# A change to a kernel

A Trainium2 kernel in raw Bass. Each change is traced through the code before it is run; then its result is given, and at the end why.

## The inputs

From the reference program:

~~~python
D_MODEL = 1024
BATCH = 1
SEQ = 1024
DEPTH = 1
CHUNK = 64
Q_BLOCK = 128
MIX_WIDTH = D_MODEL
MLA_HEADS = 4
QK_NOPE_DIM = 128
QK_ROPE_DIM = 64
V_HEAD_DIM = 128
Q_LORA_RANK = 256
KV_LORA_RANK = 128
MLA_WIDTH = MLA_HEADS * V_HEAD_DIM
POOL_WIDTH = MIX_WIDTH - MLA_WIDTH
POOL_WINDOWS = (2, 4, 8, 16)
POOL_GROUPS = len(POOL_WINDOWS)
POOL_GROUP_DIM = POOL_WIDTH // POOL_GROUPS
IN_COLS = Q_LORA_RANK + KV_LORA_RANK + QK_ROPE_DIM + POOL_WIDTH
D_FF = ((8 * D_MODEL + 3 * 256 - 1) // (3 * 256)) * 256
ROPE_THETA = 10000.0
EPS = 1e-6
SM_SCALE = (QK_NOPE_DIM + QK_ROPE_DIM) ** -0.5
N_MOD = 6
kernel_name = "hybrid_mla_pool_adaln_block"
_drawn_inputs = setup_inputs
def setup_inputs(seed: int = 0) -> dict:
    key = jax.random.key(seed)
    ks = jax.random.split(key, 24)
    f32 = jnp.float32
    nrm = lambda k, shape, s: jax.random.normal(k, shape, f32) * s
    gain = lambda k, shape: 1.0 + 0.05 * jax.random.normal(k, shape, f32)
    x = jax.random.normal(ks[0], (BATCH, SEQ, D_MODEL), f32)
    c = jax.random.normal(ks[1], (BATCH, D_MODEL), f32)
    offset = jax.random.randint(ks[2], (BATCH, 1), 0, 8192, dtype=jnp.int32)
    positions = offset + jnp.arange(SEQ, dtype=jnp.int32)[None, :]
    return {
        "x": x,
        "c": c,
        "positions": positions,
        "w_ada": nrm(ks[3], (DEPTH, D_MODEL, N_MOD * D_MODEL), 0.5 * D_MODEL ** -0.5),
        "b_ada": nrm(ks[4], (DEPTH, N_MOD * D_MODEL), 0.02),
        "g_mix": gain(ks[5], (DEPTH, D_MODEL)),
        "w_in": nrm(ks[6], (DEPTH, D_MODEL, IN_COLS), D_MODEL ** -0.5),
        "g_q": gain(ks[7], (DEPTH, Q_LORA_RANK)),
        "g_kv": gain(ks[8], (DEPTH, KV_LORA_RANK)),
        "w_uq": nrm(ks[9], (DEPTH, Q_LORA_RANK, MLA_HEADS, QK_NOPE_DIM + QK_ROPE_DIM), Q_LORA_RANK ** -0.5),
        "w_uk": nrm(ks[10], (DEPTH, KV_LORA_RANK, MLA_HEADS, QK_NOPE_DIM), KV_LORA_RANK ** -0.5),
        "w_uv": nrm(ks[11], (DEPTH, KV_LORA_RANK, MLA_HEADS, V_HEAD_DIM), KV_LORA_RANK ** -0.5),
        "w_pool": nrm(ks[12], (DEPTH, POOL_GROUPS, POOL_GROUP_DIM, POOL_GROUP_DIM), POOL_GROUP_DIM ** -0.5),
        "pool_scale": gain(ks[13], (DEPTH, POOL_WIDTH)),
        "w_o": nrm(ks[14], (DEPTH, MIX_WIDTH, D_MODEL), MIX_WIDTH ** -0.5),
        "g_ffn": gain(ks[15], (DEPTH, D_MODEL)),
        "w_gate": nrm(ks[16], (DEPTH, D_MODEL, D_FF), D_MODEL ** -0.5),
        "w_up": nrm(ks[17], (DEPTH, D_MODEL, D_FF), D_MODEL ** -0.5),
        "w_down": nrm(ks[18], (DEPTH, D_FF, D_MODEL), D_FF ** -0.5),
        "g_final": gain(ks[19], (D_MODEL,)),
    }
def setup_inputs(seed=0):
    import zlib
    import numpy as np
    out = dict(_drawn_inputs(seed))
    spreads = {}
    factors = {'g_mix': 5.294,
     'g_q': 8.0,
     'g_kv': 8.0,
     'w_uk': 2.846,
     'pool_scale': 5.703,
     'g_ffn': 3.862}
    for name, (base, spread) in spreads.items():
        noise = np.random.default_rng([zlib.crc32(name.encode()), seed]).standard_normal(out[name].shape)
        drawn = base * np.exp(spread * noise) if base else spread * noise
        out[name] = __import__('jax').numpy.asarray(drawn.astype(out[name].dtype))
    for name, factor in factors.items():
        out[name] = (out[name] * factor).astype(out[name].dtype)
    return out
~~~

## The kernel

This version passes the check below. Parts that the changes do not touch are left out, as marked.

~~~python
from contextlib import ExitStack
import numpy as np
import concourse.bass as bass
from concourse import mybir
ALU = mybir.AluOpType
ACT = mybir.ActivationFunctionType
AX = mybir.AxisListType
F32 = mybir.dt.float32
F32R = mybir.dt.float32r
BF16 = mybir.dt.bfloat16
I32 = mybir.dt.int32
P = 128
SEQ = 1024
D = 1024
KT = D // P
NT = SEQ // P
HALF = 512
HEADS = 4
NOPE = 128
ROPE = 64
RH = ROPE // 2
QR = 256
LAT = 128
VD = 128
TM = QR + LAT + ROPE
TMW = TM + ROPE
CHUNK = 64
GROUPS = 4
PADW = 16
DFF = 2816
FT = DFF // P
NC = FT // 2
EPS = 1e-6
SCALE = float((NOPE + ROPE) ** -0.5)
MASKED = -float(2.0 ** 100)
HI, LO = 0, 1
PASSES = ((HI, LO), (HI, HI), (LO, HI))
RSQRT_MAGIC = float(0x5F3759DF)
ROUND_MAGIC = float(3 * 2 ** 22)
N_ROWS = 48 + 8 + 8 + 4
ROW_MIX, ROW_FFN, ROW_POOL = 48, 56, 64
KB = 1024
def two_pi_parts():
    rest, parts = 2 * np.pi, []
    for _ in range(4):
        e = int(np.floor(np.log2(rest))) - 6
        part = float(np.floor(rest / 2.0 ** e) * 2.0 ** e)
        parts.append(part)
        rest -= part
    return parts + [float(np.float32(rest))]
def hybrid_block(nc, x, c, positions, w_ada, b_ada, g_mix, w_in, g_q, g_kv, w_uq, w_uk, w_uv,
# ... lines 52 to 55 left out
    nc.alloc_sbuf_tensor("arena", [P, (229344 - base) // 4], F32)
    def at(name, kb, shape, dt=F32):
        return nc.alloc_sbuf_tensor_at(name, shape, dt, offset=base + int(kb * KB))
    def sem(name):
        return enter(nc.semaphore(name))
    X = at("X", 0, [P, NT, D])
    PT = at("PT", 0, [P, 2, NT, HEADS, P], F32R)
    U = at("U", 0, [P, GROUPS, PADW + SEQ])
    UR = at("UR", 0, [P, GROUPS, PADW + SEQ], F32R)
    WIN = at("WIN", 16.25, [P, 2, PADW + SEQ])
    ropeK = at("ropeK", 16.25, [P, 2, NT, 2, RH])
    ropeQ = at("ropeQ", 16.25, [P, 2, HEADS, 2, RH])
    QRD = at("QRD", 18.25, [P, 2, HEADS, 2, ROPE])
    WP = at("WP", 24.5, [P, 2, GROUPS, P], F32R)
    WPraw = at("WPraw", 26.5, [P, GROUPS, P])
    HT = at("HT", 32, [P, 2, KT, SEQ], F32R)
    HTf = at("HTf", 64, [P, KT, SEQ])
    ADA0 = at("ADA0", 32, [P, 4, 4, HALF])
    QRAW = at("QRAW", 32, [P, NT, HEADS, ROPE])
    QN = at("QN", 40, [P, 2, 2, HALF], F32R)
    POOLHI = at("POOLHI", 64, [P, GROUPS, SEQ], F32R)
    QS = at("QS", 64, [P, HEADS, SEQ], F32R)
    WTM = at("WTM", 96, [P, 2, KT, TM], F32R)
    WTMraw = at("WTMraw", 110, [P, KT, TM])
    LT = at("LT", 96, [P, 3, 2, SEQ], F32R)
    PR = at("PR", 96, [P, HEADS, SEQ])
    WUV = at("WUV", 120, [P, 2, HEADS, VD], F32R)
    WUVraw = at("WUVraw", 122, [P, HEADS, VD])
    WU = at("WU", 124, [P, 2, 2, KT, P], F32R)
    WUraw = at("WUraw", 124, [P, 2, 2, KT, P])
    ADAS = at("ADAS", 124, [P, 4, 4, HALF])
# ... lines 87 to 89 left out
    WUQ = at("WUQ", 140, [P, 2, 2, HEADS, NOPE + ROPE], F32R)
    WUQraw = at("WUQraw", 146, [P, 2, HEADS, NOPE + ROPE])
    WUK = at("WUK", 152, [P, 2, HEADS, LAT], F32R)
    WUKraw = at("WUKraw", 152, [P, HEADS, NOPE])
    TMO = at("TMO", 156, [P, NT, TMW])
    JUNK = at("JUNK", 188, [P, SEQ])
    ACC = at("ACC", 172, [P, 2, HALF])
    OL = at("OL", 172, [P, 2, HALF], F32R)
    CKV = at("CKV", 176, [P, 2, NT, LAT], F32R)
    KRT = at("KRT", 184, [P, 2, SEQ], F32R)
    COS = at("COS", 192, [P, NT, RH])
    SIN = at("SIN", 193, [P, NT, RH])
    GQ = at("GQ", 194, [P, QR])
    GKV = at("GKV", 195, [P, LAT])
    ROWS = at("ROWS", 195.5, [P, P])
    ANG = at("ANG", 176, [P, NT, RH])
    TURN = at("TURN", 177, [P, NT, RH])
    SHALF = at("SHALF", 178, [P, NT, RH])
    SQUART = at("SQUART", 179, [P, NT, RH])
    SHROW = at("SHROW", 180, [P, 2, HALF])
# ... lines 110 to 119 left out
    WOraw = [[WO0raw[:, k, :] for k in range(KT)], [WO1raw[k][:] for k in range(KT)]]
    MIX = [at("MIX0", 164, [P, HALF]), at("MIX1", 168, [P, HALF])]
    JUNK2 = at("JUNK2", 180, [P, SEQ])
    XN = at("XN", 184, [P, 2, D])
    ADA2 = at("ADA2", 180, [P, 2, 4, HALF])
    ACTS = at("ACTS", 96, [P, 4, 2, SEQ], F32R)
    WGU = at("WGU", 128, [P, 2, 2, 2, KT, P], F32R)
    WGUraw = at("WGUraw", 128, [P, 2, 2, 2, KT, P])
    WD = at("WD", 160, [P, 2, 2, D], F32R)
# ... lines 129 to 131 left out
    HID = at("HID", 176, [P, 2, HALF])
    IDENT = at("IDENT", 196, [P, P])
    ONES = at("ONES", 196.5, [P, P])
    MASKQ = at("MASKQ", 197, [P, P], BF16)
    MASKK = at("MASKK", 197.25, [P, P], BF16)
    o = 197.5
    def small(name, n, dt=F32):
        nonlocal o
        t = at(name, o, [P, n], dt)
        o += (4 * n + 31) // 32 * 32 / KB
        return t
    COLS = small("COLS", N_ROWS)
    MOD = small("MOD", 32)
    G1 = small("G1", KT)
    G2 = small("G2", KT)
    CT = small("CT", KT)
    CS = small("CS", KT)
    POSI = small("POSI", NT, I32)
    POSF = small("POSF", NT)
    FREQ = small("FREQ", RH)
    INV = small("INV", 16)
    SS = small("SS", 16)
    VAR = small("VAR", 16)
    RS = small("RS", 16)
    RT = small("RT", 16)
    RI = small("RI", 16, I32)
    VHALF = small("VHALF", 1)
    NEGM = small("NEGM", 32)
    SUM = small("SUM", 32)
    RSUM = small("RSUM", 32)
# ... lines 162 to 168 left out
    PS = enter(nc.psum_tensor("PS", [P, 8, HALF], F32))
    names = """c_in rows_in pos_in freq_in gq_in gkv_in gt_in wp_in wuv_in wuq_in wuk_in gfin_in out_done
        pool_const  act_silu ang_ready sin_ready trig_ready dve_step pool_step
        ss1 rs1 xn1 t1 gt_zero acc_done sh1_rows sh1_out sh1_sum colsum modcols gt_ready rowsT
        hmod h_hi h_ready wtm_hi wtm_ready tm_done tm_out tm_norm kr_ready ckv_hi ckv_ready
        wu_hi wu_ready u_done u_out windowed pooled lt_T lt_hi lt_lo pool_hi pool_lo wp_hi wp_ready pm_done pm_y pm_hi pm_lo
        wuq_hi wuq_ready wukT wuk_hi wuk_ready wuv_hi wuv_ready
        qr_done qr_raw qr_rot qr_dup qr_T qr_hi qr_lo qn_done qn_hi qn_lo ql_done ql_hi ql_lo
        s_done negmax exp_done p_norm p_T pt_hi pt_lo pv_done ol_hi ol_lo op_done y_hi y_lo
        wo_hi wo_ready mix_done mix_gated x_new ss2 rs2 xn2 t2 ev2 h2_hi h2_ready
        wgu_hi wgu_ready wd_fold wd_hi wd_ready gu_half silu hid act_hi act_ready
        d_bank d_free ss3 rs3 fin""".split()
    S = {n: sem(n) for n in names}
    x_in = [sem(f"x_in{t}") for t in range(NT)]
    sc1_in = [sem(f"sc1_in{i}") for i in range(4)]
# ... lines 184 to 187 left out
    wo_in = [sem(f"wo_in{i}") for i in range(4)]
# ... lines 189 to 197 left out
    wo_d = w_o.rearrange("l (k p) n -> p (l k) n", p=P)
    wuq_d = w_uq.rearrange("l (k p) h d -> p (l k) h d", p=P)
    DVE_CHUNKS = (2, 3, 4, 5, 6, 7, 8, 9, 10, 11)
    N_PIECES = 2 * len(DVE_CHUNKS)
    def ada_piece(j):
        if j < 4:
            return ADA0[:, j], sc1_in[j], 16
        ring = ADA1 if j < 8 else ADA2
        return ring[:, j % 2], ada_in[j % 2], 16 * ((j - 4) // 2 + 1)
    def ada_source(ch, kh):
        return ada_d[:, 4 * kh:4 * kh + 4, ch * HALF:(ch + 1) * HALF]
    def flat(ap):
        return ap.rearrange("p a b -> p (a b)")
    def tok(t):
        return slice(t * P, (t + 1) * P)
    def half(i):
        return slice(i * HALF, (i + 1) * HALF)
    BLOCKS = list(range(NT - 1, -1, -1))
    UNITS = [(n_, h, j0) for n_ in range(NT) for h in range(HEADS) for j0 in range(0, BLOCKS[n_] + 1, 4)]
    def units(n_, h):
        return [(q, j0, min(4, BLOCKS[n_] + 1 - j0)) for q, (a, b, j0) in enumerate(UNITS) if (a, b) == (n_, h)]
    def units_done(n_, h):
        return units(n_, h)[-1][0] + 1
    def steps(n_):
        if n_ == 0:
            return [("S", h) for h in range(HEADS)]
        if BLOCKS[n_ - 1] >= 4:
            return [(what, h) for h in range(HEADS) for what in "TS"]
        return [("T", 0), ("T", 1), ("S", 0), ("T", 2), ("T", 3), ("S", 1), ("S", 2), ("S", 3)]
    GORDER = list(range(GROUPS - 1, -1, -1))
    WO1_ORDER = (0, 4, 1, 5, 2, 6, 3, 7)
    block = enter(nc.Block())
    @block.sync
    def _(sp):
        def load_ada(j):
            buf, s, _ = ada_piece(j)
            if j == 4:
                sp.wait_ge(S["sh1_rows"], 1)
            elif j == 8:
                sp.wait_ge(S["op_done"], NT)
            elif j == 16:
                sp.wait_ge(S["t2"], NT)
            if j >= 4:
                sp.wait_ge(S["acc_done"], j - 1)
            sp.dma_start(buf, ada_source(DVE_CHUNKS[j // 2], j % 2)).then_inc(s, 16)
        sp.dma_start(CT[:], c.rearrange("b (p t) -> p (b t)", t=KT)).then_inc(S["c_in"], 16)
        def load_sh1(j):
            sp.dma_start(ADAS[:, j], ada_source(j // 2, j % 2)).then_inc(sh1_in[j], 16)
        def load_x(t):
            sp.dma_start(X[:, t, :], x_d[t]).then_inc(x_in[t], 16)
        load_sh1(0)
# ... lines 249 to 270 left out
        def load_wu(i):
            g = GORDER[i]
            sp.dma_start(WUraw[:, i % 2, LO], win_d[:, :, TM + g * P:TM + (g + 1) * P]).then_inc(wu_in[i % 2], 16)
# ... lines 274 to 287 left out
        for i in (2, 3):
            sp.wait_ge(S["u_done"], 2 * (i - 1))
            load_wu(i)
        sp.wait_ge(S["ql_done"], 8)
        for i in range(4):
            sp.dma_start(WO0raw[:, 2 * i:2 * i + 2, :], wo_d[:, 2 * i:2 * i + 2, half(0)]).then_inc(wo_in[i], 16)
        for n_, tiles in ((4, (7, 6, 3, 2)), (NT, (5, 4, 1, 0))):
            sp.wait_ge(S["pv_done"], n_)
            for t in tiles:
                load_x(t)
        load_ada(8)
        load_ada(9)
        for k in WO1_ORDER:
            sp.dma_start(WOraw[1][k], wo_d[:, k, half(1)]).then_inc(wo_in[k % 4], 16)
        for j in range(10, 16):
            load_ada(j)
        def load_wgu(f, s):
            sp.dma_start(WGUraw[:, s, LO, 0], gate_d[:, :, bass.ds(f * P, P)]).then_inc(wgu_in[s], 16)
            sp.dma_start(WGUraw[:, s, LO, 1], up_d[:, :, bass.ds(f * P, P)]).then_inc(wgu_in[s], 16)
        def load_wd(i, buf=WDraw):
            sp.dma_start(buf[:], down_d[:, bass.ds(2 * i, 2), :]).then_inc(wd_in, 16)
# ... lines 309 to 314 left out
        def chunk_loads(i):
            for s in range(2):
                sp.wait_ge(S["gu_half"], 4 * i + s + 3)
                load_wgu(2 * i + 2 + s, s)
            if not isinstance(i, int) or i > 0:
                sp.wait_ge(S["d_bank"], 16 * i)
                load_wd(i)
# ... lines 322 to 336 left out
    def _(pool):
        n = 0
        def then(ins):
            nonlocal n
            n += 1
            ins.then_inc(S["pool_step"], 1)
            pool.wait_ge(S["pool_step"], n)
        then(pool.memset(IDENT[:], 0.0))
        then(pool.affine_select(out=IDENT[:], in_=IDENT[:], compare_op=ALU.not_equal, fill=1.0, base=0,
                                pattern=[[-1, P]], channel_multiplier=1))
# ... lines 347 to 362 left out
        def wu_hi(g):
            pool.wait_ge(wu_in[g % 2], 16 * (g // 2 + 1))
            pool.tensor_scalar(flat(WU[:, g % 2, HI]), flat(WUraw[:, g % 2, LO]), 1.0, 0.0, ALU.mult, ALU.add).then_inc(S["wu_hi"], 1)
        wu_hi(0)
        wu_hi(1)
# ... lines 368 to 376 left out
        def twice(ap):
            return ap.rearrange("p t (o d) -> p t o d", o=1).broadcast_to([P, NT, 2, RH])
# ... lines 379 to 428 left out
        def x_add(m, c_, t):
            pool.wait_ge(S["mix_gated"], m + 1)
            if c_ == 0:
                pool.wait_ge(x_in[t], 32)
            pool.tensor_tensor(X[:, t, half(c_)], X[:, t, half(c_)], MIX[m % 2][:], ALU.add).then_inc(S["x_new"], 1)
        for m, t in enumerate(BLOCKS):
            x_add(m, 0, t)
        def h2_hi(t):
            pool.wait_ge(S["ev2"], t + 1)
            pool.tensor_scalar(HT[:, HI, :, tok(t)], HTf[:, :, tok(t)], 1.0, 0.0, ALU.mult, ALU.add).then_inc(S["h2_hi"], 1)
        def wd_fold(i, buf=WDraw):
            pool.wait_ge(wd_in, 16 * i + 16)
            for r in range(2):
                ins = pool.tensor_tensor(buf[:, r], buf[:, r], GT2[:], ALU.mult)
            ins.then_inc(S["wd_fold"], 1)
# ... lines 444 to 456 left out
    def _(act):
# ... lines 458 to 462 left out
        def squares1(t):
            act.wait_ge(x_in[t], 16)
            act.activation(JUNK[:], X[:, t, :], ACT.Square, accum_out=SS[:, t:t + 1]).then_inc(S["ss1"], 1)
            act.wait_ge(S["ss1"], t + 1)
        def modulate1(t):
            act.wait_ge(S["t1"], t + 1)
            act.wait_ge(S["modcols"], 1)
            for k in range(KT):
                last = act.activation(HTf[:, k, tok(t)], PS[:, 2 * (t % 2) + k // 4, (k % 4) * P:(k % 4 + 1) * P],
                                      ACT.Identity, scale=G1[:, k:k + 1], bias=MOD[:, k:k + 1])
            last.then_inc(S["hmod"], 1)
        def tm_out(t):
            act.wait_ge(S["tm_done"], t + 1)
            b = 4 + t % 2
            act.activation(TMO[:, t, 0:TM], PS[:, b, 0:TM], ACT.Copy)
            act.activation(JUNK2[:, 0:QR], PS[:, b, 0:QR], ACT.Square, accum_out=SS[:, t:t + 1])
            act.activation(JUNK2[:, QR:QR + LAT], PS[:, b, QR:QR + LAT], ACT.Square,
                           accum_out=SS[:, 8 + t:9 + t]).then_inc(S["tm_out"], 1)
            act.wait_ge(S["tm_out"], t + 1)
# ... lines 482 to 494 left out
        def u_out(i):
            g = GORDER[i]
            for hf in range(2):
                act.wait_ge(S["u_done"], 2 * i + hf + 1)
                act.activation(U[:, g, PADW + hf * HALF:PADW + (hf + 1) * HALF], PS[:, hf, :], ACT.Copy).then_inc(S["u_out"], 1)
        def lt_hi(t):
            act.wait_ge(S["lt_T"], t + 1)
            b = 2 + t % 2
            act.activation(LT[:, :, HI, tok(t)], PS[:, b, 0:3 * P].rearrange("p (k n) -> p k n", k=3), ACT.Copy)
            act.activation(KRT[:, HI, tok(t)], PS[:, b, 3 * P:], ACT.Copy).then_inc(S["lt_hi"], 1)
        def pooled_hi(i):
            g = GORDER[i]
            act.wait_ge(S["pooled"], i + 1)
            act.wait_ge(S["u_done"], 2 * GROUPS)
            act.activation(POOLHI[:, g], U[:, g, PADW:], ACT.Copy).then_inc(S["pool_hi"], 1)
        u_out(0)
        u_out(1)
# ... lines 512 to 516 left out
        act.wait_ge(S["wukT"], 1)
        act.activation(WUK[:, HI].rearrange("p h c -> p (h c)"), PS[:, 4, :], ACT.Copy).then_inc(S["wuk_hi"], 1)
        u_out(3)
        for i, t in enumerate(BLOCKS):
            act.wait_ge(S["qr_done"], i + 1)
            act.activation(QRAW[:, t].rearrange("p h d -> p (h d)"), PS[:, 2 + i % 2, 0:HEADS * ROPE], ACT.Copy).then_inc(S["qr_raw"], 1)
        for i in range(GROUPS):
            pooled_hi(i)
        def pm_y(m):
            g, hf = GORDER[m // 2], m % 2
            act.wait_ge(S["pm_done"], m + 1)
            act.activation(HTf[:, 4 + g, half(hf)], PS[:, m % 2, :], ACT.Copy,
                           scale=COLS[:, ROW_POOL + g:ROW_POOL + g + 1]).then_inc(S["pm_y"], 1)
        def ql_hi(i):
            hf, h = 1 - i // 4, i % 4
            act.wait_ge(S["ql_done"], i + 1)
            act.activation(QLhi[:, h, half(hf)], PS[:, 6 + i % 2, :], ACT.Copy).then_inc(S["ql_hi"], 1)
        def qr_twice(i):
            act.wait_ge(S["qr_rot"], i + 1)
            act.activation(QRD[:, i % 2, :, 1], QRD[:, i % 2, :, 0], ACT.Copy).then_inc(S["qr_dup"], 1)
        for m in range(8):
            pm_y(m)
            if m in (3, 5):
                qr_twice((m - 3) // 2)
        for i, t in enumerate(BLOCKS):
            act.wait_ge(S["qn_done"], i + 1)
            if i >= 2:
                act.wait_ge(S["ql_done"], i - 1)
            act.activation(QN[:, i % 2, HI], PS[:, 4 + i % 2, :], ACT.Copy).then_inc(S["qn_hi"], 1)
            if i >= 1:
                ql_hi(i - 1)
            g, hf = GORDER[i // 2], i % 2
            act.wait_ge(S["pm_y"], 8)
            act.activation(HT[:, HI, 4 + g, half(hf)], HTf[:, 4 + g, half(hf)], ACT.Copy).then_inc(S["pm_hi"], 1)
            act.wait_ge(S["qr_T"], i + 1)
            act.activation(QS[:, :, tok(t)], PS[:, 2 + i % 2, :].rearrange("p (h n) -> p h n", h=HEADS), ACT.Copy).then_inc(S["qr_hi"], 1)
            if i < NT - 2:
                qr_twice(i + 2)
        ql_hi(7)
        def softmax_exp(n_, b, h):
            m = 4 * n_ + h
            act.wait_ge(S["negmax"], m + 1)
            if n_ >= 1:
                act.wait_ge(S["p_T"], units_done(n_ - 1, h))
            sl = 2 * (h % 2)
            act.activation(PR[:, h, 0:(b + 1) * P], flat(PS[:, sl:sl + 2, :])[:, 0:(b + 1) * P], ACT.Exp,
                           scale=SCALE, bias=NEGM[:, m:m + 1], accum_out=SUM[:, m:m + 1]).then_inc(S["exp_done"], 1)
        def turned_hi(n_, h):
            for q, j0, nj in units(n_, h):
                act.wait_ge(S["p_T"], q + 1)
                if h == 0 and n_ >= 1:
                    act.wait_ge(S["pv_done"], n_)
                act.activation(PT[:, HI, j0:j0 + nj, h, :],
                               PS[:, 4 + q % 2, 0:nj * P].rearrange("p (j n) -> p j n", j=nj), ACT.Copy).then_inc(S["pt_hi"], 1)
        def latent_hi(n_):
            act.wait_ge(S["pv_done"], n_ + 1)
            if n_ >= 1:
                act.wait_ge(S["op_done"], n_)
            act.activation(OL[:, HI], PS[:, 6, :], ACT.Copy).then_inc(S["ol_hi"], 1)
        def out_hi(n_):
            act.wait_ge(S["op_done"], n_ + 1)
            act.activation(HT[:, HI, 0:HEADS, tok(BLOCKS[n_])], PS[:, 7, :].rearrange("p (h n) -> p h n", h=HEADS),
                           ACT.Copy).then_inc(S["y_hi"], 1)
        for n_, b in enumerate(BLOCKS):
            for what, h in steps(n_):
                if what == "T":
                    turned_hi(n_ - 1, h)
                else:
                    softmax_exp(n_, b, h)
            if n_ >= 2:
                out_hi(n_ - 2)
            if n_ >= 1:
                latent_hi(n_ - 1)
        for h in range(HEADS):
            turned_hi(NT - 1, h)
        out_hi(NT - 2)
        latent_hi(NT - 1)
        out_hi(NT - 1)
        act.wait_ge(S["op_done"], NT)
        for k in WO1_ORDER:
            act.wait_ge(wo_in[k % 4], 48)
            act.activation(WOhi[1][k], WOraw[1][k], ACT.Copy).then_inc(S["wo_hi"], 1)
        def squares2(t):
            act.wait_ge(S["x_new"], NT + t + 1)
            if t == 0:
                act.wait_ge(S["acc_done"], 16)
            act.activation(JUNK2[:], X[:, t, :], ACT.Square, accum_out=SS2[:, t:t + 1]).then_inc(S["ss2"], 1)
            act.wait_ge(S["ss2"], t + 1)
        def modulate2(t):
            act.wait_ge(S["t2"], t + 1)
            act.wait_ge(S["modcols"], 2)
            for k in range(KT):
                bank = 4 + 2 * (t % 2) + k // 4
                last = act.activation(HTf[:, k, tok(t)], PS[:, bank, (k % 4) * P:(k % 4 + 1) * P], ACT.Identity,
                                      scale=G2[:, k:k + 1], bias=MOD[:, 16 + k:17 + k])
            last.then_inc(S["ev2"], 1)
        def wgu_hi(i, s):
            act.wait_ge(wgu_in[s], 32 * i + 32)
            act.activation(WGU[:, s, HI].rearrange("p a k n -> p (a k n)"),
                           WGUraw[:, s, LO].rearrange("p a k n -> p (a k n)"), ACT.Copy).then_inc(S["wgu_hi"], 1)
        def wd_hi(i, rows=WD, raw=WDraw):
            act.wait_ge(S["wd_fold"], i + 1)
            act.activation(flat(rows[:, HI]), flat(raw[:]), ACT.Copy).then_inc(S["wd_hi"], 1)
        for t in range(NT):
            squares2(t)
# ... lines 622 to 626 left out
        modulate2(NT - 1)
        def chunk_act(i, par, more=True):
            first = isinstance(i, int) and i == 0
            if not first:
                wgu_hi(i, 1)
            for hf in range(2):
                for s in range(2):
# ... lines 634 to 638 left out
                    act.wait_ge(S["hid"], m + 1)
                    act.activation(ACTS[:, 2 * par + s, HI, half(hf)], HID[:, s], ACT.Copy).then_inc(S["act_hi"], 1)
                    if hf == 1 and s == 0:
                        if not first:
# ... lines 643 to 657 left out
    def _(dve):
        n = 0
        def then(ins):
            nonlocal n
            n += 1
            ins.then_inc(S["dve_step"], 1)
            dve.wait_ge(S["dve_step"], n)
# ... lines 665 to 683 left out
        def accumulate(j):
            buf, s, v = ada_piece(j)
            o_, kh = divmod(j, 2)
            ch = DVE_CHUNKS[o_]
            dve.wait_ge(s, v)
            gate_sum = ch in (4, 5, 10, 11)
            if gate_sum:
                dve.wait_ge(S["gt_in"], 32)
                acc = (GT1 if ch < 6 else GT2)[:, half(ch % 2)]
            else:
                acc = ACC[:, ch % 2]
                if kh == 0 and o_ >= 2:
                    dve.wait_ge(S["colsum"], o_ - 1)
            for t in range(4):
                cs = CS[:, 4 * kh + t:4 * kh + t + 1]
                if not gate_sum and kh == 0 and t == 0:
                    ins = dve.tensor_scalar(acc, buf[:, t, :], cs, None, ALU.mult)
                else:
                    ins = dve.scalar_tensor_tensor(acc, buf[:, t, :], cs, acc, ALU.mult, ALU.add)
                if t < 3:
                    then(ins)
            ins.then_inc(S["acc_done"], 1)
            dve.wait_ge(S["acc_done"], j + 1)
        def xn1(t):
            dve.tensor_scalar(X[:, t, :], X[:, t, :], RS[:, t:t + 1], None, ALU.mult).then_inc(S["xn1"], 1)
        def lo(out_, full, hi, ready):
            dve.tensor_tensor(out_, full, hi.bitcast(F32), ALU.subtract).then_inc(ready, 1)
# ... lines 711 to 729 left out
        def roots1(t0):
            dve.wait_ge(S["ss1"], t0 + 2)
            inverse_root(RS[:, t0:t0 + 2], SS[:, t0:t0 + 2], 2, D, S["rs1"])
            dve.wait_ge(S["rs1"], t0 // 2 + 1)
            xn1(t0)
            xn1(t0 + 1)
        def h_lo(t):
            dve.wait_ge(S["h_hi"], t + 1)
            lo(HT[:, LO, :, tok(t)], HTf[:, :, tok(t)], HT[:, HI, :, tok(t)], S["h_ready"])
# ... lines 739 to 753 left out
        def wu_lo(g):
            dve.wait_ge(S["wu_hi"], g + 1)
            lo(flat(WU[:, g % 2, LO]), flat(WUraw[:, g % 2, LO]), flat(WU[:, g % 2, HI]), S["wu_ready"])
        def gate(n_):
            dve.wait_ge(S["colsum"], (3, 4, 9, 10)[n_])
            gt = GT1 if n_ < 2 else GT2
            dve.tensor_copy(gt[:, half(n_ % 2)], PS[:, 6 + n_ % 2 if n_ < 2 else 4 + n_ % 2, :]).then_inc(S["gt_ready"], 1)
# ... lines 761 to 787 left out
        def lt_lo(t):
            dve.wait_ge(S["lt_hi"], t + 1)
            b = 2 + t % 2
            dve.tensor_tensor(LT[:, :, LO, tok(t)], PS[:, b, 0:3 * P].rearrange("p (k n) -> p k n", k=3),
                              LT[:, :, HI, tok(t)].bitcast(F32), ALU.subtract)
            lo(KRT[:, LO, tok(t)], PS[:, b, 3 * P:], KRT[:, HI, tok(t)], S["lt_lo"])
        def pooled(i):
            g = GORDER[i]
            dve.wait_ge(S["windowed"], i + 1)
            sums = WIN[:, (0, 1, 0, 1)[g], PADW:]
            dve.scalar_tensor_tensor(U[:, g, PADW:], sums, 1.0 / 2 ** (g + 1), U[:, g, PADW:],
                                     ALU.mult, ALU.subtract).then_inc(S["pooled"], 1)
# ... lines 800 to 823 left out
        def pm_lo(m):
            g, hf = GORDER[m // 2], m % 2
            dve.wait_ge(S["pm_hi"], m + 1)
            lo(HT[:, LO, 4 + g, half(hf)], HTf[:, 4 + g, half(hf)], HT[:, HI, 4 + g, half(hf)], S["pm_lo"])
        def ql_lo(i):
            hf, h = 1 - i // 4, i % 4
            dve.wait_ge(S["ql_hi"], i + 1)
            lo(QLlo[:, h, half(hf)], PS[:, 6 + i % 2, :], QLhi[:, h, half(hf)], S["ql_lo"])
# ... lines 832 to 839 left out
               QS[ROPE:P, :, tok(t)], S["qr_lo"])
        ql_lo(7)
        def row_max(n_, h):
            m = 4 * n_ + h
            dve.wait_ge(S["s_done"], m + 1)
            sl = 2 * (h % 2)
            then(dve.tensor_reduce(RSUM[:, m:m + 1], flat(PS[:, sl:sl + 2, :])[:, 0:(BLOCKS[n_] + 1) * P], AX.X, ALU.max))
            dve.tensor_scalar(NEGM[:, m:m + 1], RSUM[:, m:m + 1], -SCALE, None, ALU.mult).then_inc(S["negmax"], 1)
        def inv_sum(n_, h):
            m, b = 4 * n_ + h, BLOCKS[n_]
            dve.wait_ge(S["exp_done"], m + 1)
            then(dve.reciprocal(RSUM[:, m:m + 1], SUM[:, m:m + 1]))
            dve.tensor_scalar(PR[:, h, 0:(b + 1) * P], PR[:, h, 0:(b + 1) * P], RSUM[:, m:m + 1], None,
                              ALU.mult).then_inc(S["p_norm"], 1)
        def turned_lo(n_, h):
            for q, j0, nj in units(n_, h):
                dve.wait_ge(S["pt_hi"], q + 1)
                dve.tensor_tensor(PT[:, LO, j0:j0 + nj, h, :],
                                  PS[:, 4 + q % 2, 0:nj * P].rearrange("p (j n) -> p j n", j=nj),
                                  PT[:, HI, j0:j0 + nj, h, :].bitcast(F32), ALU.subtract).then_inc(S["pt_lo"], 1)
        def latent_lo(n_):
            dve.wait_ge(S["ol_hi"], n_ + 1)
            lo(OL[:, LO], PS[:, 6, :], OL[:, HI], S["ol_lo"])
        def out_lo(n_):
            dve.wait_ge(S["y_hi"], n_ + 1)
            t = tok(BLOCKS[n_])
            lo(HT[:, LO, 0:HEADS, t], PS[:, 7, :].rearrange("p (h n) -> p h n", h=HEADS), HT[:, HI, 0:HEADS, t], S["y_lo"])
        for n_ in range(NT):
            for what, h in steps(n_):
                if what == "T":
                    turned_lo(n_ - 1, h)
                    continue
                row_max(n_, h)
                if h >= 1:
                    inv_sum(n_, h - 1)
            if n_ >= 2:
                out_lo(n_ - 2)
            inv_sum(n_, HEADS - 1)
            if n_ >= 1:
                latent_lo(n_ - 1)
        for h in range(HEADS):
            turned_lo(NT - 1, h)
        out_lo(NT - 2)
        latent_lo(NT - 1)
        def wo_lo(j):
            k = WO1_ORDER[j]
            dve.wait_ge(S["wo_hi"], KT + j + 1)
            lo(WOlo[1][k], WOraw[1][k], WOhi[1][k], S["wo_ready"])
        def gated(m, c_):
            dve.wait_ge(S["mix_done"], m + 1)
            if m >= 2:
                dve.wait_ge(S["x_new"], m - 1)
            dve.tensor_tensor(MIX[m % 2][:], PS[:, m % 4, :], GT1[:, half(c_)], ALU.mult).then_inc(S["mix_gated"], 1)
        for m in range(NT):
            gated(m, 0)
            if m == 0:
                out_lo(NT - 1)
            else:
                accumulate(7 + m)
            if m >= 4:
                wo_lo(2 * m - 8)
                wo_lo(2 * m - 7)
        accumulate(15)
        def wgu_lo(i, s):
            dve.wait_ge(S["wgu_hi"], 2 * i + s + 1)
            dve.tensor_tensor(WGU[:, s, LO].rearrange("p a k n -> p (a k n)"),
                              WGUraw[:, s, LO].rearrange("p a k n -> p (a k n)"),
                              WGU[:, s, HI].bitcast(F32).rearrange("p a k n -> p (a k n)"), ALU.subtract).then_inc(S["wgu_ready"], 1)
        def h2_lo(t):
            dve.wait_ge(S["h2_hi"], t + 1)
            lo(HT[:, LO, :, tok(t)], HTf[:, :, tok(t)], HT[:, HI, :, tok(t)], S["h2_ready"])
        def xn2(t):
            dve.wait_ge(S["ss2"], t + 1)
            inverse_root(RS2[:, t:t + 1], SS2[:, t:t + 1], 1, D, S["rs2"])
            dve.wait_ge(S["rs2"], t + 1)
            if t >= 2:
                dve.wait_ge(S["t2"], t - 1)
            dve.tensor_scalar(XN[:, t % 2], X[:, t, :], RS2[:, t:t + 1], None, ALU.mult).then_inc(S["xn2"], 1)
        for t in range(NT):
            gated(NT + t, 1)
            if t == 0:
                dve.wait_ge(S["colsum"], 8)
                then(dve.tensor_tensor(MOD[:, 16:32], PS[:, 7, 16:32], COLS[:, 24:40], ALU.add))
                dve.scalar_tensor_tensor(G2[:], MOD[:, 24:32], 1.0, COLS[:, ROW_FFN:ROW_FFN + 8],
                                         ALU.add, ALU.mult).then_inc(S["modcols"], 1)
            if t >= 1:
                xn2(t - 1)
            if t >= 2:
                h2_lo(t - 2)
            if t == 5:
                wgu_lo(0, 0)
        xn2(NT - 1)
        wgu_lo(0, 1)
        h2_lo(NT - 2)
        h2_lo(NT - 1)
        def hid(m, r):
            dve.wait_ge(S["silu"], m + 1)
            dve.tensor_tensor(HID[:, r], HID[:, r], PS[:, 2 * r + 1, :], ALU.mult).then_inc(S["hid"], 1)
        def act_lo(m, r, slot, hf):
            dve.wait_ge(S["act_hi"], m + 1)
            lo(ACTS[:, slot, LO, half(hf)], HID[:, r], ACTS[:, slot, HI, half(hf)], S["act_ready"])
        def wd_lo(i, rows=WD, raw=WDraw):
            dve.wait_ge(S["wd_hi"], i + 1)
            lo(flat(rows[:, LO]), flat(raw[:]), flat(rows[:, HI]), S["wd_ready"])
        def add_down(i):
            for m in range(2 * NT):
                t, c_ = divmod(m, 2)
                dve.wait_ge(S["d_bank"], 16 * i + m + 1)
                dve.tensor_tensor(X[:, t, half(c_)], PS[:, 4 + m % 4, :], X[:, t, half(c_)], ALU.add).then_inc(S["d_free"], 1)
        def chunk_dve(i, par, more=True):
            first = isinstance(i, int) and i == 0
            if not first:
                wgu_lo(i, 1)
            for hf in range(2):
                for s in range(2):
                    m = 4 * i + 2 * hf + s
                    hid(m, s)
                    act_lo(m, s, 2 * par + s, hf)
                    if hf == 1 and s == 0 and not first:
                        wd_lo(i - 1)
                    if first and m == 0:
                        accumulate(18)
                        accumulate(19)
            if more:
                wgu_lo(i + 1, 0)
            if not first:
                add_down(i - 1)
        accumulate(16)
        accumulate(17)
        chunk_dve(0, 0)
        gate(2)
        gate(3)
        dve.sem_inc(S["d_free"], 4)
        with dve.Fori(0, (NC - 3) // 2) as j:
            for par in (1, 0):
# ... lines 975 to 978 left out
        def finish(t0, n_):
            dve.wait_ge(S["ss3"], t0 + n_)
            inverse_root(RS3[:, t0:t0 + n_], SS3[:, t0:t0 + n_], n_, D, S["rs3"])
            dve.wait_ge(S["gfin_in"], 16)
            for t in range(t0, t0 + n_):
                if t == t0:
                    dve.wait_ge(S["rs3"], {0: 1, 2: 2, 4: 3, 6: 4, 7: 5}[t])
                dve.scalar_tensor_tensor(X[:, t, :], X[:, t, :], RS3[:, t:t + 1], GT1[:], ALU.mult, ALU.mult).then_inc(S["fin"], 1)
        for m in range(2 * NT):
            t, c_ = divmod(m, 2)
            dve.wait_ge(S["d_bank"], 16 * (NC - 1) + m + 1)
            dve.tensor_tensor(X[:, t, half(c_)], PS[:, 4 + m % 4, :], X[:, t, half(c_)], ALU.add).then_inc(S["d_free"], 1)
            if m in (5, 9, 13):
                finish((m - 5) // 2, 2)
# ... lines 993 to 995 left out
    def _(pe):
        def product(ps, terms):
            terms = list(terms)
            for n_, (l, r) in enumerate(terms):
                ins = pe.matmul(ps, l, r, start=(n_ == 0), stop=(n_ == len(terms) - 1))
            return ins
        pe.wait_ge(S["pool_const"], 1)
        def col_sum(o_):
            ch = DVE_CHUNKS[o_]
            pe.wait_ge(S["acc_done"], 2 * o_ + 2)
            if ch in (4, 5, 10, 11):
                gt, bank = (GT1, 6 + ch % 2) if ch < 6 else (GT2, 4 + ch % 2)
                if ch == 4:
                    pe.wait_ge(S["modcols"], 1)
                pe.matmul(PS[:, bank, :], ONES[:], gt[:, half(ch % 2)], start=True, stop=True).then_inc(S["colsum"], 1)
                return
            col = 4 * ch if ch < 4 else 16 + 4 * (ch - 6)
            for j in range(4):
                ins = pe.matmul(PS[:, 7, col + j:col + j + 1], ACC[:, ch % 2, j * P:(j + 1) * P], ONES[:, 0:1], start=True, stop=True)
            ins.then_inc(S["colsum"], 1)
# ... lines 1016 to 1030 left out
        def turn_x1(t):
            pe.wait_ge(S["xn1"], t + 1)
            if t >= 2:
                pe.wait_ge(S["hmod"], t - 1)
            for k in range(KT):
                ins = pe.transpose(PS[:, 2 * (t % 2) + k // 4, (k % 4) * P:(k % 4 + 1) * P], X[:, t, k * P:(k + 1) * P], IDENT[:])
            ins.then_inc(S["t1"], 1)
# ... lines 1038 to 1048 left out
        def pool_group(i):
            pe.wait_ge(S["wu_ready"], i + 1)
            for hf in range(2):
                if i >= 1:
                    pe.wait_ge(S["u_out"], 2 * i - 1 + hf)
                product(PS[:, hf, :], [(WU[:, i % 2, a, k, :], HT[:, b, k, half(hf)]) for k in range(KT) for a, b in PASSES]
                        ).then_inc(S["u_done"], 1)
        def turn_latents(t):
            pe.wait_ge(S["tm_norm"], NT)
            pe.wait_ge(S["kr_ready"], 1)
            if t >= 2:
                pe.wait_ge(S["lt_lo"], t - 1)
            for i, c0 in enumerate((0, P, QR, QR + LAT)):
                ins = pe.transpose(PS[:, 2 + t % 2, i * P:(i + 1) * P], TMO[:, t, c0:c0 + P], IDENT[:])
            ins.then_inc(S["lt_T"], 1)
# ... lines 1064 to 1094 left out
        def q_nope(i):
            hf, h = 1 - i // 4, i % 4
            if i == 0:
                pe.wait_ge(S["wuk_ready"], 1)
            if i >= 2:
                pe.wait_ge(S["qn_lo"], i - 1)
            product(PS[:, 4 + i % 2, :], [(WUQ[:, a, k, h, 0:NOPE], LT[:, k, b, half(hf)]) for k in range(2) for a, b in PASSES]
                    ).then_inc(S["qn_done"], 1)
        def q_latent(i):
            h = i % 4
            if i == 0:
                pe.wait_ge(S["gt_ready"], 2)
            pe.wait_ge(S["qn_lo"], i + 1)
            if i >= 2:
                pe.wait_ge(S["ql_lo"], i - 1)
            product(PS[:, 6 + i % 2, :], [(WUK[:, a, h, :], QN[:, i % 2, b, :]) for a, b in PASSES]).then_inc(S["ql_done"], 1)
        def turn_rope(i):
            pe.wait_ge(S["qr_dup"], i + 1)
            pe.wait_ge(S["qr_raw"], NT)
            if i >= 2:
                pe.wait_ge(S["qr_lo"], i - 1)
            for h in range(HEADS):
                ins = pe.transpose(PS[:, 2 + i % 2, h * P:(h + 1) * P], QRD[:, i % 2, h].rearrange("p a d -> p (a d)"), IDENT[:])
            ins.then_inc(S["qr_T"], 1)
# ... lines 1119 to 1124 left out
        QL = (QLhi, QLlo)
# ... lines 1126 to 1147 left out
        def turn_p(n_, h):
            pe.wait_ge(S["p_norm"], 4 * n_ + h + 1)
            for q, j0, nj in units(n_, h):
                if q >= 2:
                    pe.wait_ge(S["pt_lo"], q - 1)
                for j in range(nj):
                    ins = pe.transpose(PS[:, 4 + q % 2, j * P:(j + 1) * P], PR[:, h, (j0 + j) * P:(j0 + j + 1) * P], IDENT[:])
                ins.then_inc(S["p_T"], 1)
        def values(n_):
            b = BLOCKS[n_]
            pe.wait_ge(S["ckv_ready"], 1)
            pe.wait_ge(S["pt_lo"], units_done(n_, HEADS - 1))
            if n_ >= 1:
                pe.wait_ge(S["ol_lo"], n_)
            product(PS[:, 6, :], [(CKV[:, a_, j, :], PT[:, b_, j].rearrange("p h n -> p (h n)"))
                                  for j in range(b + 1) for a_, b_ in PASSES]).then_inc(S["pv_done"], 1)
        def up_values(n_):
            pe.wait_ge(S["wuv_ready"], 1)
            pe.wait_ge(S["ol_lo"], n_ + 1)
            if n_ >= 1:
                pe.wait_ge(S["y_lo"], n_)
            for h in range(HEADS):
                ins = product(PS[:, 7, h * P:(h + 1) * P], [(WUV[:, a_, h, :], OL[:, b_, h * P:(h + 1) * P]) for a_, b_ in PASSES])
            ins.then_inc(S["op_done"], 1)
        for n_ in range(NT):
            for what, h in steps(n_):
# ... lines 1174 to 1183 left out
        def mix(m):
            c_, t = (0, BLOCKS[m]) if m < NT else (1, m - NT)
            if c_ == 0:
                pe.wait_ge(S["y_lo"], m + 1)
            if m == 0:
                pe.wait_ge(S["pm_lo"], 8)
                pe.wait_ge(S["exp_done"], 4 * NT)
            pe.wait_ge(S["wo_ready"], KT * (c_ + 1))
            if m >= 4:
                pe.wait_ge(S["mix_gated"], m - 3)
            W = {HI: WOhi[c_], LO: WOlo[c_]}
            product(PS[:, m % 4, :], [(HT[:, a_, k, tok(t)], W[b_][k]) for k in range(KT) for a_, b_ in PASSES]
                    ).then_inc(S["mix_done"], 1)
        def turn_x(t):
            pe.wait_ge(S["xn2"], t + 1)
            if t >= 2:
                pe.wait_ge(S["ev2"], t - 1)
            for k in range(KT):
                ins = pe.transpose(PS[:, 4 + 2 * (t % 2) + k // 4, (k % 4) * P:(k % 4 + 1) * P], XN[:, t % 2, k * P:(k + 1) * P], IDENT[:])
            ins.then_inc(S["t2"], 1)
        mix(0)
        up_values(NT - 2)
        values(NT - 1)
        mix(1)
        up_values(NT - 1)
        for m in range(2, 2 * NT):
            mix(m)
            if m in (4, 6, 7, 8):
                col_sum({4: 4, 6: 5, 7: 6, 8: 7}[m])
            if m >= NT + 2:
                turn_x(m - NT - 2)
        def gate_up(i, s, hf, first=False):
            if hf == 0:
                pe.wait_ge(S["wgu_ready"], 2 * i + s + 1)
            m = 4 * i + 2 * hf + s
            if not first:
                pe.wait_ge(S["hid"], m - 1)
            for a in range(2):
                ins = product(PS[:, 2 * s + a, :], [(WGU[:, s, w_, a, k, :], HT[:, h_, k, half(hf)])
                                                    for k in range(KT) for w_, h_ in PASSES])
            ins.then_inc(S["gu_half"], 1)
        def down(i, par, rows=WD):
            pe.wait_ge(S["wd_ready"], i + 1)
            pe.wait_ge(S["act_ready"], 4 * i + 4)
            for m in range(2 * NT):
                t, c_ = divmod(m, 2)
                pe.wait_ge(S["d_free"], 16 * i + m + 1)
                product(PS[:, 4 + m % 4, :], [(ACTS[:, 2 * par + s, a_, tok(t)], rows[:, b_, s, half(c_)])
                                              for s in range(2) for a_, b_ in PASSES]).then_inc(S["d_bank"], 1)
        pe.wait_ge(S["h2_ready"], 4)
        for s in range(2):
            pe.wait_ge(S["mix_gated"], 2 * NT - 2 + 2 * s)
            gate_up(0, s, 0, first=True)
            turn_x(NT - 2 + s)
        pe.wait_ge(S["h2_ready"], NT)
        for s in range(2):
            gate_up(0, s, 1)
        col_sum(8)
        col_sum(9)
        def chunk_pe(i, par):
            for hf in range(2):
                for s in range(2):
                    gate_up(i, s, hf)
            down(i - 1, 1 - par)
# ... lines 1248 to 1254 left out
_INS = ["x", "c", "positions", "w_ada", "b_ada", "g_mix", "w_in", "g_q", "g_kv", "w_uq", "w_uk", "w_uv",
        "w_pool", "pool_scale", "w_o", "g_ffn", "w_gate", "w_up", "w_down", "g_final"]
def kernel(**inputs):
# ... lines 1258 to 1261 left out
    for name in _INS:
        a = np.ascontiguousarray(inputs[name])
        arrays[f"in_{name}"] = a
        args.append(nc.dram_tensor(f"in_{name}", a.shape, mybir.dt.from_np(a.dtype), kind="ExternalInput").ap())
    f = np.power(10000.0, -np.arange(RH) / RH).astype(np.float32)
    arrays["freqs"] = f
    args.append(nc.dram_tensor("freqs", f.shape, F32, kind="ExternalInput").ap())
    args.append(nc.dram_tensor("out", (1, SEQ, D), F32, kind="ExternalOutput").ap())
# ... lines 1270 to 1273 left out
~~~

## The check

Each version is built for the chip and then run in the instruction-level simulator with its race detector on. The run must end, and the outputs must be finite and agree with the reference within bounds. A version can fail by a data race, a semaphore race, a deadlock, NaN or inf, wrong values, a read of memory that it has not written, or a refusal by the build. The simulator fills memory that was never written with NaN and refuses most reads of bytes that still belong to an earlier tile. The race detector takes semaphore waits and drains, with what follows from them, as order. Queue order serves between TensorE's matmuls and transposes, except in the row-tile case below; on another engine it does not order a compute instruction's write after an earlier compute instruction's read, whatever the distance. It also counts as data races, when nothing orders them, two engines on one PSUM bank and 32-partition quadrant, reads included; two matmuls from different row tiles of one tiling mode into one bank and quadrant; and two Pool instructions in which different Q7 cores both read or both write the same 16 partitions, the cores being counted from each operand's start partition. A wait on an engine's compute instruction covers its earlier compute instructions. Most reads of SBUF or PSUM bytes last written under another tensor's name are refused, padding included.

## Change 1, to the kernel above

~~~diff
--- before.py
+++ after.py
@@ -174,7 +174,7 @@
         wu_hi wu_ready u_done u_out windowed pooled lt_T lt_hi lt_lo pool_hi pool_lo wp_hi wp_ready pm_done pm_y pm_hi pm_lo
         wuq_hi wuq_ready wukT wuk_hi wuk_ready wuv_hi wuv_ready
         qr_done qr_raw qr_rot qr_dup qr_T qr_hi qr_lo qn_done qn_hi qn_lo ql_done ql_hi ql_lo
-        s_done negmax exp_done p_norm p_T pt_hi pt_lo pv_done ol_hi ol_lo op_done y_hi y_lo
+        s_done negmax exp_done rsum p_norm p_T pt_hi pt_lo pv_done ol_hi ol_lo op_done y_hi y_lo
         wo_hi wo_ready mix_done mix_gated x_new ss2 rs2 xn2 t2 ev2 h2_hi h2_ready
         wgu_hi wgu_ready wd_fold wd_hi wd_ready gu_half silu hid act_hi act_ready
         d_bank d_free ss3 rs3 fin""".split()
@@ -233,8 +233,6 @@
             buf, s, _ = ada_piece(j)
             if j == 4:
                 sp.wait_ge(S["sh1_rows"], 1)
-            elif j == 8:
-                sp.wait_ge(S["op_done"], NT)
             elif j == 16:
                 sp.wait_ge(S["t2"], NT)
             if j >= 4:
@@ -291,14 +289,17 @@
         sp.wait_ge(S["ql_done"], 8)
         for i in range(4):
             sp.dma_start(WO0raw[:, 2 * i:2 * i + 2, :], wo_d[:, 2 * i:2 * i + 2, half(0)]).then_inc(wo_in[i], 16)
-        for n_, tiles in ((4, (7, 6, 3, 2)), (NT, (5, 4, 1, 0))):
+        for n_, tiles in ((4, (7, 6, 3, 2)), (NT, (5, 4))):
             sp.wait_ge(S["pv_done"], n_)
             for t in tiles:
                 load_x(t)
+        sp.wait_ge(S["op_done"], NT)
+        for k in WO1_ORDER:
+            sp.dma_start(WOraw[1][k], wo_d[:, k, half(1)]).then_inc(wo_in[k % 4], 16)
         load_ada(8)
         load_ada(9)
-        for k in WO1_ORDER:
-            sp.dma_start(WOraw[1][k], wo_d[:, k, half(1)]).then_inc(wo_in[k % 4], 16)
+        load_x(1)
+        load_x(0)
         for j in range(10, 16):
             load_ada(j)
         def load_wgu(f, s):
@@ -561,6 +562,10 @@
             sl = 2 * (h % 2)
             act.activation(PR[:, h, 0:(b + 1) * P], flat(PS[:, sl:sl + 2, :])[:, 0:(b + 1) * P], ACT.Exp,
                            scale=SCALE, bias=NEGM[:, m:m + 1], accum_out=SUM[:, m:m + 1]).then_inc(S["exp_done"], 1)
+        def normalise(n_, h):
+            m, b = 4 * n_ + h, BLOCKS[n_]
+            act.wait_ge(S["rsum"], m + 1)
+            act.activation(PR[:, h, 0:(b + 1) * P], PR[:, h, 0:(b + 1) * P], ACT.Copy, scale=RSUM[:, m:m + 1]).then_inc(S["p_norm"], 1)
         def turned_hi(n_, h):
             for q, j0, nj in units(n_, h):
                 act.wait_ge(S["p_T"], q + 1)
@@ -583,6 +588,9 @@
                     turned_hi(n_ - 1, h)
                 else:
                     softmax_exp(n_, b, h)
+                    if h >= 1:
+                        normalise(n_, h - 1)
+            normalise(n_, HEADS - 1)
             if n_ >= 2:
                 out_hi(n_ - 2)
             if n_ >= 1:
@@ -843,14 +851,12 @@
             m = 4 * n_ + h
             dve.wait_ge(S["s_done"], m + 1)
             sl = 2 * (h % 2)
-            then(dve.tensor_reduce(RSUM[:, m:m + 1], flat(PS[:, sl:sl + 2, :])[:, 0:(BLOCKS[n_] + 1) * P], AX.X, ALU.max))
-            dve.tensor_scalar(NEGM[:, m:m + 1], RSUM[:, m:m + 1], -SCALE, None, ALU.mult).then_inc(S["negmax"], 1)
+            then(dve.tensor_reduce(NEGM[:, m:m + 1], flat(PS[:, sl:sl + 2, :])[:, 0:(BLOCKS[n_] + 1) * P], AX.X, ALU.max))
+            dve.tensor_scalar(NEGM[:, m:m + 1], NEGM[:, m:m + 1], -SCALE, None, ALU.mult).then_inc(S["negmax"], 1)
         def inv_sum(n_, h):
-            m, b = 4 * n_ + h, BLOCKS[n_]
+            m = 4 * n_ + h
             dve.wait_ge(S["exp_done"], m + 1)
-            then(dve.reciprocal(RSUM[:, m:m + 1], SUM[:, m:m + 1]))
-            dve.tensor_scalar(PR[:, h, 0:(b + 1) * P], PR[:, h, 0:(b + 1) * P], RSUM[:, m:m + 1], None,
-                              ALU.mult).then_inc(S["p_norm"], 1)
+            dve.reciprocal(RSUM[:, m:m + 1], SUM[:, m:m + 1]).then_inc(S["rsum"], 1)
         def turned_lo(n_, h):
             for q, j0, nj in units(n_, h):
                 dve.wait_ge(S["pt_hi"], q + 1)
@@ -872,9 +878,9 @@
                 row_max(n_, h)
                 if h >= 1:
                     inv_sum(n_, h - 1)
+            inv_sum(n_, HEADS - 1)
             if n_ >= 2:
                 out_lo(n_ - 2)
-            inv_sum(n_, HEADS - 1)
             if n_ >= 1:
                 latent_lo(n_ - 1)
         for h in range(HEADS):
@@ -894,12 +900,11 @@
             gated(m, 0)
             if m == 0:
                 out_lo(NT - 1)
-            else:
-                accumulate(7 + m)
-            if m >= 4:
-                wo_lo(2 * m - 8)
-                wo_lo(2 * m - 7)
-        accumulate(15)
+            if 2 <= m < 6:
+                wo_lo(2 * m - 4)
+                wo_lo(2 * m - 3)
+            if m >= 2:
+                accumulate(6 + m)
         def wgu_lo(i, s):
             dve.wait_ge(S["wgu_hi"], 2 * i + s + 1)
             dve.tensor_tensor(WGU[:, s, LO].rearrange("p a k n -> p (a k n)"),
@@ -917,18 +922,21 @@
             dve.tensor_scalar(XN[:, t % 2], X[:, t, :], RS2[:, t:t + 1], None, ALU.mult).then_inc(S["xn2"], 1)
         for t in range(NT):
             gated(NT + t, 1)
-            if t == 0:
+            if t < 2:
+                accumulate(14 + t)
+            if t == 2:
                 dve.wait_ge(S["colsum"], 8)
                 then(dve.tensor_tensor(MOD[:, 16:32], PS[:, 7, 16:32], COLS[:, 24:40], ALU.add))
                 dve.scalar_tensor_tensor(G2[:], MOD[:, 24:32], 1.0, COLS[:, ROW_FFN:ROW_FFN + 8],
                                          ALU.add, ALU.mult).then_inc(S["modcols"], 1)
             if t >= 1:
                 xn2(t - 1)
-            if t >= 2:
-                h2_lo(t - 2)
-            if t == 5:
+            if t >= 3:
+                h2_lo(t - 3)
+            if t == 6:
                 wgu_lo(0, 0)
         xn2(NT - 1)
+        h2_lo(NT - 3)
         wgu_lo(0, 1)
         h2_lo(NT - 2)
         h2_lo(NT - 1)
@@ -941,8 +949,10 @@
         def wd_lo(i, rows=WD, raw=WDraw):
             dve.wait_ge(S["wd_hi"], i + 1)
             lo(flat(rows[:, LO]), flat(raw[:]), flat(rows[:, HI]), S["wd_ready"])
-        def add_down(i):
+        def add_down(i, wgu_next=False):
             for m in range(2 * NT):
+                if m == 3 and wgu_next:
+                    wgu_lo(i + 2, 0)
                 t, c_ = divmod(m, 2)
                 dve.wait_ge(S["d_bank"], 16 * i + m + 1)
                 dve.tensor_tensor(X[:, t, half(c_)], PS[:, 4 + m % 4, :], X[:, t, half(c_)], ALU.add).then_inc(S["d_free"], 1)
@@ -957,15 +967,13 @@
                     act_lo(m, s, 2 * par + s, hf)
                     if hf == 1 and s == 0 and not first:
                         wd_lo(i - 1)
-                    if first and m == 0:
-                        accumulate(18)
-                        accumulate(19)
-            if more:
+                    if first and m < 2:
+                        accumulate(16 + 2 * m)
+                        accumulate(17 + 2 * m)
+            if first:
                 wgu_lo(i + 1, 0)
-            if not first:
-                add_down(i - 1)
-        accumulate(16)
-        accumulate(17)
+            else:
+                add_down(i - 1, wgu_next=more)
         chunk_dve(0, 0)
         gate(2)
         gate(3)
@@ -1208,10 +1216,11 @@
         up_values(NT - 1)
         for m in range(2, 2 * NT):
             mix(m)
-            if m in (4, 6, 7, 8):
-                col_sum({4: 4, 6: 5, 7: 6, 8: 7}[m])
+            if m in (5, 7, 8, 10):
+                col_sum({5: 4, 7: 5, 8: 6, 10: 7}[m])
             if m >= NT + 2:
                 turn_x(m - NT - 2)
+        turn_x(NT - 2)
         def gate_up(i, s, hf, first=False):
             if hf == 0:
                 pe.wait_ge(S["wgu_ready"], 2 * i + s + 1)
@@ -1234,7 +1243,8 @@
         for s in range(2):
             pe.wait_ge(S["mix_gated"], 2 * NT - 2 + 2 * s)
             gate_up(0, s, 0, first=True)
-            turn_x(NT - 2 + s)
+            if s == 0:
+                turn_x(NT - 1)
         pe.wait_ge(S["h2_ready"], NT)
         for s in range(2):
             gate_up(0, s, 1)
~~~

### Trace

1. Hunks, in the diff's order.
 - Names: one semaphore, `rsum`.
 - `load_ada`: the `op_done` wait at j == 8 is dropped.
 - SP: `op_done >= NT` now stands before the `WOraw[1]` loads, then ADA pieces 8 and 9, then X tiles 1 and 0.
 - ACT: `normalise` scales PR in place by RSUM and increments `p_norm`. It is called after `softmax_exp(n_, h+1)`, and for the last head before `out_hi`.
 - DVE `row_max`/`inv_sum`: the maximum goes to NEGM, RSUM holds only the reciprocal, and the last `inv_sum` precedes `out_lo`.
 - DVE mix phase: `wo_lo` runs at m = 2..5, accumulates 8..13 at m = 2..7, and 14, 15 at t = 0, 1. MOD/G2 move to t = 2, `h2_lo` lags by 3, and `wgu_lo(0, 0)` is at t = 6.
 - DVE FFN: `wgu_lo(i+1, 0)` moves into `add_down` at m == 3. Accumulates 16..19 move into chunk 0.
 - PE: `col_sum` 4..7 come after mixes 5, 7, 8, 10. `turn_x(6)` follows the mix loop and `turn_x(7)` follows `gate_up(0, 0, 0)`.

2. Names and semaphores. `rsum` is in `names`, so `S["rsum"]` exists. The printed list holds about 130 names plus a few dozen listed semaphores, against the 256 on the core, of which some are reserved. `rsum` has one incrementer (`inv_sum`, DVE) and one waiter (ACT), in m order. `p_norm` moves wholly to ACT and no DVE increment remains.

3. Is the ADA2 write safe without the j == 8 wait? ADA2 covers 180 to 196 KB, over KRT and others. SP itself runs `sp.wait_ge(S["op_done"], NT)` before `load_ada(8)`, so the order holds. `load_ada(8)` needs `acc_done` 7 and `load_ada(9)` needs 8; both come from accumulates up to 7, since the old code also passed these waits before accumulate 8 could have data.

4. X tiles 1 and 0 load later. They lie over PT; `pv_done >= NT` precedes them on SP. `x_add` waits `x_in[t], 32` and reaches tiles 1 and 0 at m = 6, 7. `load_ada(10)`, which needs accumulate 8, comes after those loads, so no cycle forms. The `wo_in` thresholds stay at 48: 16 from WO0 plus two WO1 pieces, so the wait needs all of them.

5. `normalise` operands. `ACT.Copy` with a [P, 1] scale is the form of `pm_y`, and the Trainium skill (ScalarE) describes scale as an immediate or a per-partition pointer. Is PR read before the exponentials land? exp increments `exp_done`; `inv_sum` waits `exp_done, m + 1`; its reciprocal increments `rsum`; `normalise` waits it. SUM and RSUM follow the same chain. The next exp into PR head h waits `p_T` for all units of (n_-1, h), `turn_p` waits `p_norm`, and `p_norm` covers `normalise`. The write after read is closed.

6. NEGM. `tensor_reduce` writes column m, `then` waits for completion, and `tensor_scalar` rewrites it in place. ACT reads it only after `negmax`. The column differs for each m, so nothing old is overwritten under a reader.

7. Can ACT and DVE block each other?
 - Block 0: ACT runs S0, S1, N0, S2, N1, S3, N2, N3. DVE runs R0, R1, I0, R2, I1, R3, I2, I3. N0 needs I0, which needs R1 and exp 0; both are available.
 - Middle block: ACT T0 S0 T1 S1 N0 T2 S2 N1 T3 S3 N2 N3; DVE has T, R and I in the same order.
 - Small blocks: T0 T1 S0 T2 T3 S1 N0 S2 N1 S3 N2 N3, matched again.
 - Would N3 wait on an `inv_sum` behind `out_lo`? `out_lo(n_-2)` waits `y_hi`, which ACT issues after N3; the old DVE place would have been a cycle. The diff moves `inv_sum(n_, HEADS - 1)` ahead of `out_lo`, which removes it.
 - PE's `turn_p(n_-1, h)` needs only `p_norm` of the preceding block, all issued before that block's `out_hi`. `scores` is left out and is unchanged.

8. DVE mix phase, first trips. At m = 0, `out_lo(7)` waits `y_hi` 8, hence `op_done` 8, hence all reads of OL. ACC (172 to 176 KB) lies over OL, so accumulate 8 at m = 2 overwrites nothing live; its first operation is a pure write. `wo_lo(0)` waits `wo_hi` 9, which ACT gives after `op_done` without any accumulate. The addresses of `WOlo[1]` are left out; at m = 2 `mix_done >= 3` also covers every earlier PE instruction, `values(7)` and `up_values(7)` among them.

9. Counts with PE.
 - `col_sum(4)` after mix 5 needs `acc_done` 10: accumulate 9, DVE m = 3.
 - `col_sum(5)` after mix 7 needs 12: accumulate 11, m = 5.
 - `col_sum(6)` after mix 8 needs 14: accumulate 13, m = 7. Mix 8 itself needs `wo_ready` 16, reached at m = 5.
 - `col_sum(7)` after mix 10 needs 16: accumulate 15, after `gated(9, 1)`, which needs only mix 9.
 - ACC reuse: accumulate 12 waits `colsum` 5 (issued after mix 5) and accumulate 14 waits 6 (after mix 7). DVE is then past `gated(6)` and `gated(8)`. No cycle.

10. Bank 7. The modulation sums sit in `PS[:, 7, 16:32]` and odd `turn_x` uses banks 6, 7. Could `turn_x(1)` overwrite the sums before MOD is formed? It waits `xn2` 2; `xn2(1)` is at DVE t = 2, after the MOD block. A wait on an engine's compute instruction covers its earlier compute instructions, so the PSUM read is done. `turn_x(0)` at m = 10 uses banks 4, 5, apart from bank 7. The `col_sum` writes there follow `out_lo(7)` through `acc_done`.

11. Later `modcols` 2. `modulate2(0)` waits for DVE t = 2, which needs `gated(10)` (`mix_done` 11, `x_new` 9), `colsum` 8 and, from t = 1, `ss2` 1. None of these needs `ev2`. JUNK2 and XN lie inside ADA2: `squares2(0)` waits `acc_done` 16, and `xn2(0)` follows it through `ss2`. Part of ACT's and Pool's loops is left out, but the x_new count needed by t = 2 is 9, already produced by `x_add` of tile 0.

12. Tail of the mix phase. `h2_lo` runs 0..4 at t = 3..7, then 5, 6, 7; count 8. `turn_x(6)` needs `xn2` 7 (t = 7) and `ev2` 5; `turn_x(7)` needs `xn2` 8 and `ev2` 6. `xn2(7)` waits `t2` 6, given by `turn_x(5)` at m = 15. `h2_ready` 4 is reached at t = 6. No wait in Pool or ACT that is printed uses `h2_ready`.

13. Accumulates 16..19. m = 0 gives 16, 17 and m = 1 gives 18, 19. Before 16, DVE needs only silu 0 and `act_hi` 1, from `gate_up(0, 0, 0)`. Before 18 it needs those for m = 1, from `gate_up(0, 1, 0)`. `col_sum(8)` waits 18 after `gate_up(0, s, 1)`, which need `hid` 1 and 2. Banks 4, 5 are free: PE waited `h2_ready` NT, behind `modulate2`. `load_ada(16)` waits `t2` NT. SP's lines around pieces 16 to 19 are left out; whatever stands before pieces 16 and 18 was satisfiable with less DVE progress than now.

14. `add_down(i-1)` calls `wgu_lo((i-1)+2, 0)`, that is i+1, once, at m == 3; chunk 0 does its own. Before it three banks have been added, fed by `down(i-1)`, which needs `wd_lo(i-1)` and the earlier `act_lo`, both earlier on DVE. The WGU load waits `gu_half` 4i+3, from this chunk's gate matmuls, and an older `d_bank` total. PE needs the result only for `gate_up(i+1, 0, 0)`, after all of `down(i-1)`, whose `d_free` DVE continues to give after `wgu_lo`. `chunk_act` is partly left out; its `wgu_hi` formerly had to finish before any add of this chunk, so it cannot depend on one.

15. Weighing. No suspicion led to a failure. The riskiest new access is the in-place PR scaling on ACT, closed by `act.wait_ge(S["rsum"], m + 1)` and by the `p_T` wait in `softmax_exp`. The riskiest order is N3 against `out_lo`, closed by the moved `inv_sum`. What remains open is the left-out `WOlo[1]` placement and ACT's FFN order. The forecast is a pass.

Verdict before the run: it passes the check (chance of passing: 87 in 100).

### Result

The version passed the check.

## Why change 1 passed

A near version deadlocked:

~~~text
DeadlockException: Deadlock detected!
simulate(): machine quiescent with 53 timeline(s) still parked — deadlock:
  core 0 I-1105: parked on SemWait { wait: SyncWait { sync_type: semaphore, id: 184, ant_name: Some("rsum"), wait_mode: sem_ge_imm, wait_value: Some(12), wait_reg: None }, receive_overhead_ns: 8 }
  core 0 I-2209: parked on SemWait { wait: SyncWait { sync_type: semaphore, id: 193, ant_name: Some("y_hi"), wait_mode: sem_ge_imm, wait_value: Some(1), wait_reg: None }, receive_overhead_ns: 7 }
[cut]
~~~

From that version to this one:

~~~diff
--- before.py
+++ after.py
@@ -879,7 +879,7 @@
                 if h >= 1:
                     inv_sum(n_, h - 1)
+            inv_sum(n_, HEADS - 1)
             if n_ >= 2:
                 out_lo(n_ - 2)
-            inv_sum(n_, HEADS - 1)
             if n_ >= 1:
                 latent_lo(n_ - 1)
~~~

The place most easily broken is the end of each attention block. `normalise` makes ACT wait on DVE there: `normalise(n_, HEADS - 1)` waits `S["rsum"], m + 1`, and ACT issues it before `out_hi(n_ - 2)`, the instruction that raises `y_hi`. DVE's `out_lo(n_ - 2)` waits on `y_hi`. So DVE must issue `inv_sum(n_, HEADS - 1)` before `out_lo(n_ - 2)`, and the changed code does.

In the near version `out_lo` came first. At `n_ == 2` the last head has m = 4·2 + 3 = 11, so ACT waits for `rsum` 12 (I-1105). DVE's `out_lo(0)` waits for `y_hi` 1 (I-2209). The increment to 12 lies behind `out_lo(0)` on DVE, and the increment to 1 lies behind `normalise(2, 3)` on ACT. Each engine's program blocks at its wait, so neither arrives. The message prints values, not engines; both values fit these lines alone. Blocks 0 and 1 call no `out_lo`, so block 2 is the first that can stop.

The kernel before the change had the same DVE order safely, because DVE itself scaled PR and ACT reached `out_hi` without waiting for the reciprocal.

The deciding rule, that a wait must not stand ahead of the increment its setter depends on, comes from the code and the message.

On a chip. No chip run of this version is shown, and a pass in the simulator leaves that open.

The trace in hindsight. The forecast was right. Step 7 decided it: it ran the orders on ACT and DVE and named the cycle that the moved `inv_sum` removes, the one the near version met.

Step 1: "Accumulates 16..19 move into chunk 0" is false of 18 and 19, which already ran there after m == 0. Step 2: "about 130 names" is false; the list holds 122 with `rsum`. Step 7: that `turn_p` "needs only `p_norm`" is false; for q >= 2 it also waits `pt_lo`, which DVE's `turned_lo` raises. Step 9: `gated(9, 1)` "needs only mix 9" is false; it also waits `x_new` 8, which Pool's column-0 adds meet. None of these bears on the verdict.

Step 13 on the SP lines around pieces 16 to 19 and step 14 on `chunk_act` reasoned over left-out lines; step 8 left the placement of `WOlo[1]` open. The pass settles these for the simulator.

To carry over. When work moves from one engine to another and adds a wait between them, write out both engines' issue orders for the first block in which every call occurs, and check that the new increment stands ahead of any wait on something the waiting engine issues later.
